# A change to a kernel

A Trainium2 kernel in raw Bass. Each change is traced through the code before it is run; then its result is given, and at the end why.

## The inputs

From the reference program:

~~~python
D_MODEL = 1024
BATCH = 1
SEQ = 1024
DEPTH = 1
EPS = 1e-6
RWKV_HEADS = 8
RWKV_HEAD_DIM = 64
D_RWKV = RWKV_HEADS * RWKV_HEAD_DIM
DECAY_LORA = 64
AAA_LORA = 64
GATE_LORA = 128
LN_X_EPS = 64e-5
MLA_HEADS = 8
QK_NOPE_DIM = 64
QK_ROPE_DIM = 32
QK_HEAD_DIM = QK_NOPE_DIM + QK_ROPE_DIM
V_HEAD_DIM = 64
D_MLA = MLA_HEADS * V_HEAD_DIM
Q_LORA = 256
KV_LORA = 128
ROPE_THETA = 10000.0
Q_BLOCK = 128
RWKV_COLS = 3 * D_RWKV + DECAY_LORA + AAA_LORA + GATE_LORA
MLA_COLS = Q_LORA + KV_LORA + QK_ROPE_DIM
N_BRANCHES = 2
D_IN = RWKV_COLS + MLA_COLS + N_BRANCHES * D_MODEL
D_BRANCH = 512
N_GROUPS = 4
EXPERTS_PER_GROUP = 8
N_EXPERTS = N_GROUPS * EXPERTS_PER_GROUP
TOP_K = 2
D_EXPERT = 256
kernel_name = "hybrid_rwkv7_mla_hmoe_adaln_block"
~~~

The reference program's inputs, by name, type and shape:

~~~text
x: float32 [1, 1024, 1024]
c: float32 [1, 1024]
positions: int32 [1, 1024]
w_ada: float32 [1, 1024, 6144]
b_ada: float32 [1, 6144]
g_norm_mix: float32 [1, 1024]
w_in: float32 [1, 1024, 4256]
mu_shift: float32 [1, 1792]
w0: float32 [1, 512]
w_decay_up: float32 [1, 64, 512]
a0: float32 [1, 512]
w_a_up: float32 [1, 64, 512]
w_g_up: float32 [1, 128, 512]
k_k: float32 [1, 512]
k_a: float32 [1, 512]
r_k: float32 [1, 8, 64]
ln_x_w: float32 [1, 512]
ln_x_b: float32 [1, 512]
g_q_a: float32 [1, 256]
w_uq: float32 [1, 256, 768]
g_kv_a: float32 [1, 128]
w_ukv: float32 [1, 128, 1024]
q_norm: float32 [1, 96]
k_norm: float32 [1, 96]
w_branch: float32 [1, 2, 512, 1024]
w_out: float32 [1, 1024, 1024]
g_norm_ffn: float32 [1, 1024]
w_router_group: float32 [1, 1024, 4]
b_router_group: float32 [1, 4]
w_router_expert: float32 [1, 1024, 32]
b_router_expert: float32 [1, 32]
w_e_gate: float32 [1, 32, 1024, 256]
w_e_up: float32 [1, 32, 1024, 256]
w_e_down: float32 [1, 32, 256, 1024]
~~~

## The kernel

This version passes the check below. Parts that the changes do not touch are left out, as marked.

~~~python
import math
from contextlib import ExitStack, contextmanager
import numpy as np
import concourse.bass as bass
from concourse import mybir
P = 128
D = 1024
SEQ = 1024
KD = D // P
NT = SEQ // P
EPS = 1e-6
HEADS = 8
N = 64
D_RWKV = HEADS * N
CT = D_RWKV // P
# ... lines 16 to 28 left out
CHUNK = 64
# ... lines 30 to 120 left out
def build(nc, x, c, w_ada, b_ada, g_norm_mix, g_norm_ffn, w_decay_up, w_a_up, w_g_up, g_q_a, w_uq, g_kv_a,
# ... lines 122 to 132 left out
    with ctx:
        def sb(st, name, shape, dt=f32):
# ... lines 135 to 162 left out
        ps = ctx.enter_context(nc.psum_tensor("ps", [P, 8, 512], f32))
# ... lines 164 to 180 left out
        def C(name):
            a, b = CONST[name]
            return cst[:, a:b]
# ... lines 184 to 190 left out
        class Rows:
# ... lines 192 to 201 left out
            def load_bias(self, sp):
                for j, part in enumerate(QUARTERS):
                    sp.dma_start(self.row[part], b_ada[:, self.cols(j)].broadcast_to([32, 512])).then_inc(self.b_in, 16)
# ... lines 205 to 212 left out
            def products(self, pe, k):
                if k == 0:
                    pe.wait_ge(self.rep_s, 1)
                pe.wait_ge(self.w_in[k % NW], 16 * (k // NW + 1))
                for j, part in enumerate(QUARTERS):
                    m = nc.tensor.matmul(ps[part, self.bank], self.crep[:, k], self.wbuf[:, k % NW, j],
                                         start=(k == 0), stop=(k == KD - 1))
                m.then_inc(self.mm, 1)
# ... lines 221 to 224 left out
            def store(self, sp, count):
                sp.wait_ge(self.done, count)
                for j, part in enumerate(QUARTERS):
                    sp.dma_start(mod_dram[:, self.cols(j)], self.row[part.start:part.start + 1]).then_inc(self.out, 16)
# ... lines 229 to 283 left out
        with phase() as st:
            hh = sb(st, "hh", [P, KD, SEQ], f32r)
# ... lines 286 to 304 left out
            with nc.Block() as block:
# ... lines 306 to 333 left out
                def _(act):
# ... lines 335 to 337 left out
                    def mla_out(t):
                        act.wait_ge(mla_mm, t + 1)
                        nc.scalar.activation(zm[:, t], ps[:, 4 + t % 2, 0:MLA_COLS], ACT.Copy).then_inc(mla_ev, 1)
# ... lines 341 to 349 left out
                    for t in range(NT):
# ... lines 351 to 353 left out
                        for g in range(2):
                            act.wait_ge(tr, 2 * t + g + 1)
                            ks = slice(4 * g, 4 * g + 4)
                            got = ps[:, 2 * (t % 2) + g].rearrange("p (a b) -> p a b", a=4)
                            nc.scalar.activation(stage[:, t % 2, ks], got, ACT.Copy)
                            high_part(hh[:, ks, t * P:(t + 1) * P], got).then_inc(h_hi, 1)
# ... lines 360 to 373 left out
                    def column_tile(i, b):
                        act.wait_ge(z_mm, 2 * i + (b + 1))
                        nc.scalar.activation(zT[:, bass.ds(2 * i + b, 1), 1:SEQ + 1],
                                             ps[:, 2 * b:2 * b + 2].rearrange("p a n -> p (a n)").unsqueeze(1),
                                             ACT.Copy).then_inc(z_ev, 1)
# ... lines 379 to 385 left out
                def _(dve):
# ... lines 387 to 390 left out
                    def tile_low(t):
                        dve.wait_ge(h_hi, 2 * t + 2)
                        cols = slice(t * P, (t + 1) * P)
                        low_part(hl[:, :, cols], stage[:, t % 2], hh[:, :, cols]).then_inc(h_lo, 1)
                    for half in range(2):
                        cols = slice(4 * half, 4 * half + 4)
                        dve.wait_ge(ssq, 4 * half + 4)
                        nc.vector.tensor_scalar(rs[:, cols], ss[:, cols], 1.0 / D, EPS, ALU.mult, ALU.add)\
                          .then_inc(rstd, 1)
                        dve.wait_ge(root, half + 1)
                        nc.vector.reciprocal(rs[:, cols], rs[:, cols]).then_inc(rstd, 1)
                        dve.wait_ge(rstd, 2 * half + 2)
# ... lines 403 to 435 left out
                def _(pe):
# ... lines 437 to 461 left out
                    def column_tile(b):
                        for n in range(2):
                            at = slice(n * 512, (n + 1) * 512)
# ... lines 465 to 576 left out
        with phase() as st:
# ... lines 578 to 583 left out
            nb = sb(st, "nb", [P, 2, HEADS, 2, N])
            mats = sb(st, "mats", [P, 2, HEADS, 4, CHUNK])
            off = sb(st, "off", [P, 2, 4, CHUNK])
            xx = sb(st, "xx", [P, HEADS, CHUNK])
            inverses = sb(st, "inverses", [P, 3, HEADS, CHUNK])
            wu = sb(st, "wu", [P, HEADS, 2, N])
            pt = sb(st, "pt", [P, CT, P])
            mt = sb(st, "mt", [P, 2, CT, N])
            rk = sb(st, "rk", [P, CT, P])
            S = sb(st, "S", [P, 2, CT, N])
            dg1 = sb(st, "dg1", [P, 2, CT, N])
            headrk = zT[:, WA, 0:CT * P].rearrange("p (c n) -> p c n", c=CT)
            dg = (zT[:, WA, 512:1024].rearrange("p (h c n) -> p h c n", c=CT, h=2), dg1[:])
            bk = (bd, ex[:, 1])
            ends = (ce, ex[:, 3])
            def nr(j):
                return factors[:, 0:2 + j % 2:1 + j % 2].rearrange("p a c n -> p c a n")
            def tt(j):
                return inverses[:, 0:2 + j % 2:1 + j % 2].rearrange("p a h n -> p h a n")
# ... lines 603 to 610 stand in the diff
            assert PER["off"] == 2 * NL
            def head(h):
                return h // 2, slice(64 * (h % 2), 64 * (h % 2) + 64)
            def chunks_first(ap):
# ... lines 615 to 622 stand in the diff
                return slice(j * P, (j + 1) * P), slice(j * P + 1, (j + 1) * P + 1)
            PERIODS = range(-1, NT + 1)
            def inv(j):
                return 0 <= j < NT
            def step(n):
                return 0 <= n < NT
            with nc.Block() as block:
                @block.gpsimd
                def _(pool):
                    def wait(name, j, n):
                        pool.wait_ge(sm[name], j * PER[name] + n)
# ... lines 634 to 647 left out
                    def decays(n):
                        wait("ex", n, 2)
                        if n >= 2:
                            wait("mp_ev", n - 2, 1)
                        for ch in range(2):
                            end = ex[:, 0, :, (ch + 1) * CHUNK - 1:(ch + 1) * CHUNK]
                            nc.gpsimd.tensor_tensor(dg[n % 2][:, ch], C("id64").unsqueeze(1).broadcast_to([P, CT, N]),
                                                    end.broadcast_to([P, CT, N]), ALU.mult).then_inc(sm["dg"], 1)
                    def inner_blocks(n):
                        for g in range(2):
                            hs = slice(4 * g, 4 * g + 4)
                            wait("pair_ev", n, 2 * g + 2)
                            if n >= 2:
                                wait("wu", n - 2, g + 1)
                            nc.gpsimd.tensor_tensor(tt(n)[:, hs, 1], mats[:, n % 2, hs, 0],
                                                    C("up1").unsqueeze(1).broadcast_to([P, 4, CHUNK]), ALU.mult)\
                              .then_inc(sm["t0"], 1)
                            wait("t0", n, 2 * g + 1)
                            nc.gpsimd.tensor_tensor(tt(n)[:, hs, 1], tt(n)[:, hs, 1],
                                                    C("id64").unsqueeze(1).broadcast_to([P, 4, CHUNK]), ALU.add)\
                              .then_inc(sm["t0"], 1)
                    def outer_blocks(n, l):
# ... lines 670 to 678 stand in the diff
                    prepare(0)
                    for j in PERIODS:
                        n = j + 1
                        if inv(j):
                            outer_blocks(j, 1)
                        if step(n):
                            chunk_ends(n)
                        if inv(j):
                            outer_blocks(j, 2)
                        if step(n):
# ... lines 689 to 698 left out
                def _(act):
                    def wait(name, j, n):
                        act.wait_ge(sm[name], j * PER[name] + n)
                    def exponentials(n):
                        wait("pre", n, 2)
                        if n:
                            wait("pair", n - 1, 2)
                        nc.scalar.activation(ex[:, 2:4], ex[:, 2:4], ACT.Exp, scale=DECAY).then_inc(sm["ex"], 1)
# ... lines 707 to 722 stand in the diff
                        nc.scalar.activation(S[:, 1 - ch].rearrange("p c n -> p (c n)"), ps[:, AB[ch], 0:CT * N],
                                             ACT.Copy).then_inc(sm["st_ev"], 1)
                    def token_rows(n, i, ready, count, bank, done):
                        wait(ready, n, count)
                        nc.scalar.activation(tok[:, n % 2, i].rearrange("p c n -> p (c n)"), ps[:, bank], ACT.Copy)\
                           .then_inc(sm[done], 1)
                    for j in PERIODS:
                        n, q = j + 1, j - 1
                        if inv(j):
                            first_inverse(j)
                            wait("bv", j, 1)
                            nc.scalar.activation(nb[:, j % 2, :, 1], ps[:, EB[1]].rearrange("p (h n) -> p h n", n=N),
                                                 ACT.Copy).then_inc(sm["bv_ev"], 1)
# ... lines 736 to 741 left out
                        if step(n):
                            token_rows(n, 2, "trv", 1, EB[0], "tokv")
                            wait("trn", n, 1)
                            nc.scalar.activation(nb[:, n % 2, :, 0], ps[:, EB[0]].rearrange("p (h n) -> p h n", n=N),
                                                 ACT.Copy).then_inc(sm["nb"], 1)
                            token_rows(n, 0, "trc", 1, EB[1], "tokc")
                        if inv(j):
                            half_products(j, 3)
                        if step(q):
                            state(q, 0)
                        if step(n):
                            token_rows(n, 1, "trc", 2, EB[0], "tokc")
# ... lines 754 to 769 stand in the diff
                        dve.wait_ge(sm[name], j * PER[name] + n)
                    nc.vector.memset(S[:], 0.0).then_inc(init, 1)
                    for c_ in range(CT):
                        nc.vector.tensor_scalar(headrk[:, c_], C("heads"), PC("r_k", c_), None, ALU.mult)\
                          .then_inc(init, 1)
                    def scans(n):
                        if n:
                            wait("mul", n - 1, 4)
# ... lines 778 to 789 left out
                    def row_factors(n):
# ... lines 791 to 795 left out
                        if n >= 2:
                            wait("mp_ev", n - 2, 2)
# ... lines 798 to 805 left out
                    def bonus(n):
# ... lines 807 to 809 left out
                        nc.vector.tensor_tensor(v, v,
                                                ps[:, EB[1]].rearrange("p (c n) -> p c n", c=CT), ALU.mult)\
                          .then_inc(sm["bon_ev"], 1)
                    def masks(n, g):
                        wait("pair", n, g + 1)
                        for hp in range(2):
                            nc.vector.tensor_tensor(by_parity(n)[:, hp, 2 * g:2 * g + 2],
                                                    ps[:, EB[hp]].rearrange("p (c m) -> p c m", c=2),
# ... lines 818 to 829 stand in the diff
                        both = ps[:, AB[0]:AB[1] + 1]
                        nc.vector.tensor_tensor(mt[:].rearrange("p a c n -> p a (c n)"), both[:, :, 0:CT * N],
                                                dg[q % 2].rearrange("p a c n -> p a (c n)"), ALU.add)\
                          .then_inc(sm["mp_ev"], 1)
                        nc.vector.tensor_tensor(chunks_first(pt[:]),
                                                both[:, :, CT * N:].rearrange("p a (c n) -> p a c n", c=CT),
                                                chunks_first(nr(q)[:, :, 1]), ALU.add).then_inc(sm["mp_ev"], 1)
                    scans(0)
# ... lines 838 to 866 left out
                def _(pe):
                    def wait(name, j, n):
                        pe.wait_ge(sm[name], j * PER[name] + n)
# ... lines 870 to 874 left out
                    def value_rows(n):
                        if n:
                            wait("pair_ev", n - 1, 3)
                        four_transposes(EB[0], zT[:, V0:V0 + CT, tokens_of(n)[1]], "trv")
                    def bonus(n):
                        wait("rk", n, 1)
                        if n:
                            wait("bv_ev", n - 1, 1)
# ... lines 883 to 890 left out
                    def end_rows(n, i):
                        wait("ce", n, i + 1)
                        if i:
                            wait("nb", n, 1)
# ... lines 895 to 897 left out
                    def pair_products(n, g):
                        if g == 0:
                            wait("mul", n, 4)
                            wait("tokc", n, 2)
                        else:
                            wait("pair_ev", n, 2)
                        for c_ in (2 * g, 2 * g + 1):
                            for i, src in enumerate(bk):
                                for hp in range(2):
                                    half = slice(64 * hp, 64 * hp + 64)
                                    for rows in CHROWS:
                                        at = (c_ % 2) * 4 * CHUNK + i * 2 * CHUNK
                                        m = nc.tensor.matmul(
                                            ps[rows, EB[hp], at:at + 2 * CHUNK].rearrange("p (a n) -> p a n", a=2),
                                            src[half, c_, rows], nr(n)[half, c_, :, rows], start=True, stop=True)
                        m.then_inc(sm["pair"], 1)
                    def value_sums(n):
                        wait("pair_ev", n, 4)
                        for h in range(HEADS):
                            for rows in CHROWS:
                                m = nc.tensor.matmul(ps[rows, EB[1], h * N:(h + 1) * N], mats[rows, n % 2, h, 2],
# ... lines 919 to 969 stand in the diff
                    def transitions(q):
                        wait("wu_ev", q, 2)
                        if q:
                            wait("st_ev", q - 1, 2)
                        for c_ in range(CT):
                            for ch, rows in enumerate(CHROWS):
                                for h in (2 * c_, 2 * c_ + 1):
                                    half = head(h)[1]
                                    nc.tensor.matmul(ps[half, AB[ch], c_ * N:(c_ + 1) * N], wu[rows, h, 0],
                                                     tok_rows(q, 0, h)[rows], start=True, stop=True)
                        for c_ in range(CT):
                            for ch, rows in enumerate(CHROWS):
                                for h in (2 * c_, 2 * c_ + 1):
                                    half = head(h)[1]
# ... lines 984 to 1005 stand in the diff
                        for c_ in range(CT):
                            at = slice(c_ * N, (c_ + 1) * N)
                            for ch, rows in enumerate(CHROWS):
                                for h in (2 * c_, 2 * c_ + 1):
                                    half = head(h)[1]
                                    if part == 0:
                                        nc.tensor.matmul(ps[half, AB[ch], at], tok_rows(q, 0, h)[rows], wu[rows, h, 1],
                                                         start=(c_ == 0), stop=False, skip_group_check=True)
                                    else:
                                        m = nc.tensor.matmul(ps[half, AB[ch], at], tok_rows(q, 1, h)[rows],
                                                             tok_rows(q, 2, h)[rows], start=False, stop=False,
                                                             skip_group_check=True)
                        if part:
                            m.then_inc(sm["si"], 1)
                    def state(q, ch):
                        if ch:
                            wait("st_ev", q, 1)
                        else:
                            wait("si", q, 1)
                        for h in range(HEADS):
                            c_, half = head(h)
# ... lines 1027 to 1042 stand in the diff
                            first_inverse(j)
                        if step(q):
                            transitions(q)
                        if inv(j):
                            half_products(j, 0)
                        if step(q):
                            inner_outputs(q, 0)
                        if inv(j):
                            products(j, 0)
                        if step(q):
# ... lines 1053 to 1066 left out
                        if inv(j):
                            products(j, 2)
                        if step(n):
                            key_rows(n)
                            end_rows(n, 0)
                        if inv(j):
                            half_products(j, 3)
                        if step(q):
                            state(q, 0)
                        if step(n):
                            end_rows(n, 1)
                        if inv(j):
# ... lines 1079 to 1095 stand in the diff
                            value_sums(n)
        kst.close()
        with phase() as st:
            wg = sb(st, "wg", [P, D_RWKV])
            yc = sb(st, "yc", [P, NT, D_RWKV])
            sq = sb(st, "sq4", [P, 2, D_RWKV])
            mean = sb(st, "mean", [P, NT * HEADS])
            var = sb(st, "var", [P, NT * HEADS])
            part = sb(st, "part", [P, 2, CT, P])
# ... lines 1105 to 1222 left out
        with ExitStack() as st5:
            qkT = sb(st5, "qkT", [P, QK, SEQ])
            vv = sb(st5, "vv", [P, NT, HEADS, N])
            with phase() as st:
# ... lines 1227 to 1251 left out
                with nc.Block() as block:
# ... lines 1253 to 1268 left out
                    def _(pool):
# ... lines 1270 to 1276 left out
                        def rope_keys(t):
                            if t >= QB:
                                pool.wait_ge(trq, 4 * (t - QB + 1))
                            nc.gpsimd.tensor_copy(
                                qk[:, t % QB, HEADS:, N:QKD],
                                zm[:, t, Q_LORA + KV_LORA:].unsqueeze(1).broadcast_to([P, HEADS, ROPE])).then_inc(pe_ev, 1)
# ... lines 1283 to 1290 left out
                    def _(act):
# ... lines 1292 to 1305 left out
                        def latents_out(t):
                            act.wait_ge(trl, t + 1)
                            nc.scalar.activation(znT[:, t % 2].rearrange("p a n -> p (a n)"), ps[:, t % 2, 0:3 * P],
                                                 ACT.Copy).then_inc(trl_ev, 1)
                        def queries_out(t):
# ... lines 1311 to 1313 left out
                            nc.scalar.activation(qk[:, t % QB, 0:HEADS].rearrange("p (a h) n -> p a (h n)", a=2),
                                                 ps[:, 2:4, 0:4 * QKD], ACT.Copy).then_inc(q_ev, 1)
# ... lines 1316 to 1321 left out
                        def values_out(t):
                            kv = ps[:, 4:6].rearrange("p a n -> p (a n)").rearrange("p (h n) -> p h n", n=P)
                            nc.scalar.activation(vv[:, t], kv[:, :, N:P], ACT.Copy).then_inc(v_ev, 1)
# ... lines 1325 to 1345 left out
                    def _(dve):
# ... lines 1347 to 1379 left out
                        def keys_out(t):
# ... lines 1381 to 1384 left out
                            nc.vector.tensor_copy(qk[:, t % QB, HEADS:, 0:N], kv[:, :, 0:N]).then_inc(k_ev, 1)
# ... lines 1386 to 1473 left out
            with phase() as st:
# ... lines 1475 to 1486 left out
                with nc.Block() as block:
# ... lines 1488 to 1495 left out
                    def _(pe):
                        def scores(n):
# ... lines 1498 to 1506 left out
                            at = (i % 4) * P
                            o = ps[:, bank + i // 4, at:at + P]
                            nc.tensor.matmul(o, q, kT_[:, i * P:(i + 1) * P], start=True, stop=False)
                            nc.tensor.matmul(o, C("ident"), C("causal"), start=False, stop=True).then_inc(s_mm, 1)
# ... lines 1511 to 1549 left out
                    def _(act):
                        for n, (h, i) in enumerate(items):
# ... lines 1552 to 1558 left out
                            if i >= 4:
# ... lines 1560 to 1562 left out
                                nc.scalar.activation(pT[:, n % 2, 4:i + 1].rearrange("p k n -> p (k n)"),
                                                     ps[:, 5, 0:(i - 3) * P], ACT.Copy).then_inc(tp_a, 1)
# ... lines 1565 to 1603 left out
        with phase() as st:
# ... lines 1605 to 1612 left out
            hh, hl = hs[:, 0], hs[:, 1]
# ... lines 1614 to 1628 left out
            with nc.Block() as block:
# ... lines 1630 to 1651 left out
                def _(pe):
                    def gate_tile(i, br, first):
# ... lines 1654 to 1656 left out
                        for k in range(KD):
# ... lines 1658 to 1660 left out
                            for n in range(2):
                                at = slice(n * 512, (n + 1) * 512)
# ... lines 1663 to 1670 left out
                    def branch_tile(i, b, first):
                        pe.wait_ge(w_lo, 2 * i + (b + 1 + N_GATES))
                        for br, mov in enumerate(((yh, yl), (vh, v_lo7))):
# ... lines 1674 to 1679 left out
                            for n in range(2):
                                at = slice(n * 512, (n + 1) * 512)
# ... lines 1682 to 1692 left out
                    for t in range(NT):
# ... lines 1694 to 1696 left out
                        for k in range(KD):
# ... lines 1698 to 1700 left out
                            for n in range(2):
                                at = slice(n * 512, (n + 1) * 512)
# ... lines 1703 to 1706 left out
                def _(act):
# ... lines 1708 to 1711 left out
                    for j in range(KD // PIECE):
                        rows = slice(PIECE * j, PIECE * (j + 1))
                        act.wait_ge(h_in[j], 16)
                        high_part(hh[:, rows], hraw[:, 1, rows]).then_inc(h_hi, 1)
# ... lines 1716 to 1751 left out
                def _(dve):
# ... lines 1753 to 1756 left out
                    for j in range(KD // PIECE):
                        rows = slice(PIECE * j, PIECE * (j + 1))
                        dve.wait_ge(h_hi, j + 1)
                        low_part(hl[:, rows], hraw[:, 1, rows], hh[:, rows]).then_inc(h_lo, 1)
# ... lines 1761 to 1811 left out
        with phase() as st:
# ... lines 1813 to 1841 left out
            with nc.Block() as block:
# ... lines 1843 to 1872 left out
                def _(act):
# ... lines 1874 to 1879 left out
                    for t in range(NT):
                        for g in range(2):
# ... lines 1882 to 1884 left out
                            nc.scalar.activation(h2T[:, t % 2, 4 * g:4 * g + 4].rearrange("p a b -> p (a b)"),
                                                 ps[:, 2 * (t % 2) + g], ACT.Copy).then_inc(tr_ev, 1)
# ... lines 1887 to 1977 left out
                def _(pe):
# ... lines 1979 to 2001 left out
                    nc.tensor.matmul(ps[:, 6, 0:NT * NE], C("before"), sel, start=True, stop=True)
                    nc.tensor.matmul(ps[:, 7, 0:NT * NE], C("ones"), sel, start=True, stop=True).then_inc(mm8, 1)
        xst.close()
        with phase() as st:
# ... lines 2006 to 2015 left out
            gt_in, xt_s, xt_ev, gmm, sg_s, hid_mid, hid_s, ht, ht_ev, dmm, y_ev, stored, listed = sems(
# ... lines 2017 to 2023 left out
            GB = (2, 3, 5)
            def steps(eng):
                return eng.value_load(table[0:1, NBLK + 1:NBLK + 2], min_val=1, max_val=NBLK // B)
            with nc.Block() as block:
# ... lines 2028 to 2059 left out
                def _(pe):
# ... lines 2061 to 2063 left out
                    def row_transposes(m, b, count):
# ... lines 2065 to 2067 left out
                        for g in range(2):
                            for j in range(4):
                                last = nc.tensor.transpose(ps[:, g, j * P:(j + 1) * P], rows[:, 4 * g + j], C("ident"))
                            last.then_inc(xt_s, 1)
                    def hidden_transposes(i, b):
# ... lines 2073 to 2076 left out
                        for k in range(2):
                            last = nc.tensor.transpose(ps[:, 4, k * P:(k + 1) * P], hrows[:, k], C("ident"))
                        last.then_inc(ht, 1)
                    def gate_up(i, b, ks):
# ... lines 2081 to 2085 left out
                        for k in ks:
                            last = nc.tensor.matmul(ps[:, GB[b]], xT[:, b, k], gu[:, b, :, k],
                                                    start=(k == 0), stop=(k == KD - 1))
                        if KD - 1 in ks:
                            last.then_inc(gmm, 1)
                    def down(i, b, c_):
# ... lines 2092 to 2095 left out
                        pe.wait_ge(y_ev, 2 * m + (c_ - 1 + FREE))
                        for k in range(2):
                            last = nc.tensor.matmul(ps[:, 6 + c_], hidT[:, b, k], dn[:, b, k, c_ * 512:(c_ + 1) * 512],
# ... lines 2099 to 2190 left out
            rows = sb(st, "rows", [P, 2 * NT, D])
# ... lines 2192 to 2236 left out
~~~

## The check

Each version is built for the chip and then run in the instruction-level simulator with its race detector on. The run must end, and the outputs must be finite and agree with the reference within bounds. A version can fail by a data race, a semaphore race, a deadlock, NaN or inf, wrong values, a read of memory that it has not written, or a refusal by the build. The simulator fills memory that was never written with NaN and refuses most reads of bytes that still belong to an earlier tile.

## Change 1, to the kernel above

~~~diff
--- before.py
+++ after.py
@@ -603,8 +603,9 @@
             def tok_rows(j, i, h):
                 return tok[:, j % 2, i, h // 2, 64 * (h % 2):64 * (h % 2) + 64]
             PER = dict(cum=4, pre=2, ex=3, rk=1, mul=4, ce=2, dg=2, trv=1, bon=1, trn=1, trc=2, tokv=1, bon_ev=1,
-                       nb=1, tokc=2, pair=2, pair_ev=4, bv=1, bv_ev=1, t0=4, t0_mm=2, t0_ev=2, off=10, x=10, x_ev=10,
-                       t=10, t_ev=10, wu=2, wu_ev=2, yi=1, si=1, mp=1, mp_ev=2, st=2, st_ev=2, y=1, y_ev=1)
+                       nb=1, tokc=2, pair=2, pair_ev=4, bv=1, bv_ev=1, t0=4, t0_mm=1, t0_ev=2, off=10, x=5, x_ev=10,
+                       t=5, t_ev=8, u=5, u_ev=6, wu=2, wu_ev=2, si=1, mp=1, mp_ev=2, st=2, st_ev=2, yd=1, y=1,
+                       y_ev=1)
             sm = {n: sem(st, "r_" + n) for n in PER}
             init = sem(st, "r_init")
             NL = len(LEVELS)
@@ -615,8 +616,12 @@
                 return ap.rearrange("p c (h n) -> p h c n", n=CHUNK)
             def chunks(ap):
                 return ap.rearrange("p c (h n) -> p (c h) n", n=CHUNK)
-            IB, AB, YB, EB = (0, 1), (2, 3), (4, 5), (6, 7)
+            IB, UB, AB, YB, EB = (0, 1), 2, (3, 4), 5, (6, 7)
             CHROWS = (slice(0, CHUNK), slice(CHUNK, P))
+            def lie(h, ch):
+                return CHROWS[ch ^ (h % 2)]
+            def of_parity(ap, hp):
+                return ap.rearrange("p (c two) n -> p two c n", two=2)[:, hp]
             def by_parity(j):
                 return mats[:, j % 2].rearrange("p (c two) k n -> p two c (k n)", two=2)
             def tokens_of(j):
@@ -670,9 +675,9 @@
                         a = CONST["offt"][0] + l * CHUNK
                         for g in range(2):
                             if l:
-                                wait("x", n, 2 * (l - 1) + g + 1)
+                                wait("x", n, l)
                             elif n:
-                                wait("x", n - 1, 2 * (NL - 1) + g + 1)
+                                wait("x", n - 1, NL)
                             nc.gpsimd.tensor_tensor(off[:, g], mats[:, n % 2, 4 * g:4 * g + 4, 0],
                                                     cst[:, a:a + CHUNK].unsqueeze(1).broadcast_to([P, 4, CHUNK]), ALU.mult)\
                               .then_inc(sm["off"], 1)
@@ -707,16 +712,15 @@
                         nc.scalar.activation(ex[:, 0], cum[:], ACT.Exp, scale=DECAY).then_inc(sm["ex"], 1)
                         nc.scalar.activation(ex[:, 1], cum[:], ACT.Exp, scale=-DECAY).then_inc(sm["ex"], 1)
                     def first_inverse(j):
-                        for g in range(2):
-                            wait("t0_mm", j, g + 1)
-                            nc.scalar.activation(tt(j)[:, 4 * g:4 * g + 4, 0],
-                                                 ps[:, IB[g], 0:4 * CHUNK].rearrange("p (h n) -> p h n", n=CHUNK),
-                                                 ACT.Copy).then_inc(sm["t0_ev"], 1)
+                        wait("t0_mm", j, 1)
+                        nc.scalar.activation(tt(j)[:, :, 0], ps[:, UB].rearrange("p (h n) -> p h n", n=CHUNK), ACT.Copy)                           .then_inc(sm["t0_ev"], 1)
+                        nc.scalar.activation(of_parity(tt(j)[:, :, 1], 1),
+                                             ps[:, IB[1], 0:4 * CHUNK].rearrange("p (h n) -> p h n", n=CHUNK), ACT.Copy)                           .then_inc(sm["t0_ev"], 1)
                     def half_products(j, l):
-                        for g in range(2):
-                            wait("x", j, 2 * l + g + 1)
-                            nc.scalar.activation(xx[:, 4 * g:4 * g + 4],
-                                                 ps[:, IB[g], 0:4 * CHUNK].rearrange("p (h n) -> p h n", n=CHUNK),
+                        wait("x", j, l + 1)
+                        for hp in range(2):
+                            nc.scalar.activation(of_parity(xx[:], hp),
+                                                 ps[:, IB[hp], 0:4 * CHUNK].rearrange("p (h n) -> p h n", n=CHUNK),
                                                  ACT.Copy).then_inc(sm["x_ev"], 1)
                     def state(q, ch):
                         wait("st", q, ch + 1)
@@ -754,16 +758,16 @@
                         if inv(j):
                             half_products(j, 4)
                         if step(q):
-                            state(q, 1)
                             wait("y", q, 1)
                             nc.scalar.activation(yrow[:, q].rearrange("p (c h n) -> p h c n", c=CT, n=N),
-                                                 ps[:, YB[0]:YB[1] + 1, 0:CT * N].rearrange("p h (c n) -> p h c n", c=CT),
+                                                 ps[:, YB].rearrange("p (h c n) -> p h c n", h=2, c=CT),
                                                  ACT.Copy).then_inc(sm["y_ev"], 1)
+                            state(q, 1)
                         if inv(j):
                             for g in range(2):
                                 wait("wu", j, g + 1)
                                 nc.scalar.activation(wu[:, 4 * g:4 * g + 4].rearrange("p h a n -> p (h a n)"),
-                                                     ps[:, IB[g]], ACT.Copy).then_inc(sm["wu_ev"], 1)
+                                                     ps[:, (UB, IB[0])[g]], ACT.Copy).then_inc(sm["wu_ev"], 1)
                 @block.vector
                 def _(dve):
                     def wait(name, j, n):
@@ -818,12 +822,21 @@
                                                     C("mask4").unsqueeze(1).broadcast_to([P, 2, 4 * CHUNK]),
                                                     ALU.mult).then_inc(sm["pair_ev"], 1)
                     def inverse(j, l):
-                        for g in range(2):
-                            wait("t", j, 2 * l + g + 1)
-                            ks = slice(0, 2) if l < NL - 1 else slice(1, 2)
-                            now = tt(j)[:, 4 * g:4 * g + 4, ks]
-                            add = ps[:, IB[g]].rearrange("p (h a n) -> p h a n", h=4, a=2)[:, :, ks]
-                            nc.vector.tensor_tensor(now, now, add, ALU.add).then_inc(sm["t_ev"], 1)
+                        if l < NL - 1:
+                            wait("t", j, l + 1)
+                            for hp in range(2):
+                                now = of_parity(tt(j)[:, :, 0], hp)
+                                nc.vector.tensor_tensor(now, now, ps[:, IB[hp], 0:4 * CHUNK]
+                                                        .rearrange("p (h n) -> p h n", n=CHUNK), ALU.add)                                  .then_inc(sm["t_ev"], 1)
+                            wait("u", j, l + 1)
+                            now = tt(j)[:, :, 1]
+                            nc.vector.tensor_tensor(now, now, ps[:, UB].rearrange("p (h n) -> p h n", n=CHUNK), ALU.add)                              .then_inc(sm["u_ev"], 1)
+                        else:
+                            wait("u", j, NL)
+                            last = [ps[:, b, 0:4 * CHUNK].rearrange("p (h n) -> p h n", n=CHUNK) for b in IB]
+                            now = of_parity(tt(j)[:, :, 1], 0)
+                            nc.vector.tensor_tensor(now, now, last[0], ALU.add).then_inc(sm["u_ev"], 1)
+                            nc.vector.tensor_copy(of_parity(tt(j)[:, :, 1], 1), last[1]).then_inc(sm["u_ev"], 1)
                     def transitions(q):
                         wait("mp", q, 1)
                         wait("dg", q, 2)
@@ -919,51 +932,63 @@
                                                      tok_rows(n, 2, h)[rows], start=True, stop=True)
                         m.then_inc(sm["bv"], 1)
                     def first_inverse(j):
-                        for g in range(2):
-                            wait("t0", j, 2 * g + 2)
-                            if j:
-                                wait("wu_ev", j - 1, g + 1)
-                            for h in range(4):
-                                for rows in CHROWS:
-                                    m = nc.tensor.matmul(ps[rows, IB[g], h * CHUNK:(h + 1) * CHUNK],
-                                                         tt(j)[rows, 4 * g + h, 1], C("id64")[rows],
+                        wait("t0", j, 4)
+                        if j:
+                            wait("wu_ev", j - 1, 2)
+                            wait("u_ev", j - 1, 6)
+                        for h in range(HEADS):
+                            for rows in CHROWS:
+                                nc.tensor.matmul(ps[rows, UB, h * CHUNK:(h + 1) * CHUNK], tt(j)[rows, h, 1],
+                                                 C("id64")[rows], start=True, stop=True)
+                            if h % 2:
+                                for ch, rows in enumerate(CHROWS):
+                                    m = nc.tensor.matmul(ps[lie(h, ch), IB[1], h // 2 * CHUNK:(h // 2 + 1) * CHUNK],
+                                                         C("id64")[rows], tt(j)[rows, h, 1], start=True, stop=True)
+                        m.then_inc(sm["t0_mm"], 1)
+                    def half_products(j, l):
+                        if l == 0:
+                            wait("t0_ev", j, 2)
+                        else:
+                            wait("t_ev", j, 2 * l)
+                        wait("off", j, 2 * l + 2)
+                        for h in range(HEADS):
+                            for ch, rows in enumerate(CHROWS):
+                                m = nc.tensor.matmul(ps[lie(h, ch), IB[h % 2], h // 2 * CHUNK:(h // 2 + 1) * CHUNK],
+                                                     off[rows, h // 4, h % 4], tt(j)[rows, h, 0], start=True, stop=True)
+                        m.then_inc(sm["x"], 1)
+                    def products(j, l):
+                        wait("x_ev", j, 2 * l + 2)
+                        if l:
+                            wait("u_ev", j, l)
+                        if l < NL - 1:
+                            for h in range(HEADS):
+                                for ch, rows in enumerate(CHROWS):
+                                    at = lie(h, ch)
+                                    m = nc.tensor.matmul(ps[rows, IB[h % 2], h // 2 * CHUNK:(h // 2 + 1) * CHUNK],
+                                                         tt(j)[at, h, 1], xx[at, h], start=True, stop=True)
+                            m.then_inc(sm["t"], 1)
+                            for h in range(HEADS):
+                                for at in CHROWS:
+                                    m = nc.tensor.matmul(ps[at, UB, h * CHUNK:(h + 1) * CHUNK], xx[at, h], tt(j)[at, h, 1],
                                                          start=True, stop=True)
-                            m.then_inc(sm["t0_mm"], 1)
-                    def half_products(j, l):
-                        for g in range(2):
-                            if l == 0:
-                                wait("t0_ev", j, g + 1)
-                            else:
-                                wait("t_ev", j, 2 * (l - 1) + g + 1)
-                            wait("off", j, 2 * l + g + 1)
-                            for h in range(4):
-                                for rows in CHROWS:
-                                    m = nc.tensor.matmul(ps[rows, IB[g], h * CHUNK:(h + 1) * CHUNK],
-                                                         off[rows, g, h], tt(j)[rows, 4 * g + h, 0],
-                                                         start=True, stop=True)
-                            m.then_inc(sm["x"], 1)
-                    def products(j, l):
-                        for g in range(2):
-                            wait("x_ev", j, 2 * l + g + 1)
-                            for h in range(4):
-                                o = ps[:, IB[g], h * 2 * CHUNK:(h + 1) * 2 * CHUNK]
-                                hh = 4 * g + h
-                                if l < NL - 1:
-                                    for rows in CHROWS:
-                                        nc.tensor.matmul(o[rows, 0:CHUNK], tt(j)[rows, hh, 1], xx[rows, hh],
-                                                         start=True, stop=True)
-                                for rows in CHROWS:
-                                    m = nc.tensor.matmul(o[rows, CHUNK:], xx[rows, hh], tt(j)[rows, hh, 1],
-                                                         start=True, stop=True)
-                            m.then_inc(sm["t"], 1)
+                        else:
+                            for h in range(HEADS):
+                                for ch, rows in enumerate(CHROWS):
+                                    at = lie(h, ch)
+                                    o = ps[rows, IB[h % 2], h // 2 * CHUNK:(h // 2 + 1) * CHUNK]
+                                    m = nc.tensor.matmul(o, xx[at, h], tt(j)[at, h, 1], start=True, stop=(h % 2 == 0))
+                                    if h % 2:
+                                        m = nc.tensor.matmul(o, C("id64")[at], tt(j)[at, h, 1], start=False, stop=True)
+                        m.then_inc(sm["u"], 1)
                     def solved(j):
                         wait("nb", j, 1)
                         wait("bv_ev", j, 1)
+                        wait("u_ev", j, 6)
                         for g in range(2):
-                            wait("t_ev", j, 2 * (NL - 1) + g + 1)
                             for h in range(4):
                                 for rows in CHROWS:
-                                    m = nc.tensor.matmul(ps[rows, IB[g], h * P:(h + 1) * P], tt(j)[rows, 4 * g + h, 1],
+                                    m = nc.tensor.matmul(ps[rows, (UB, IB[0])[g], h * P:(h + 1) * P],
+                                                         tt(j)[rows, 4 * g + h, 1],
                                                          nb[rows, j % 2, 4 * g + h].rearrange("p a n -> p (a n)"),
                                                          start=True, stop=True)
                             m.then_inc(sm["wu"], 1)
@@ -984,22 +1009,22 @@
                                     m = nc.tensor.matmul(ps[half, AB[ch], CT * N + c_ * CHUNK:CT * N + (c_ + 1) * CHUNK],
                                                          wu[rows, h, 0], mats[rows, q % 2, h, 1], start=True, stop=True)
                         m.then_inc(sm["mp"], 1)
+                    def out_cols(h):
+                        at = (h % 2 * CT + h // 2) * N
+                        return slice(at, at + N)
                     def inner_outputs(q, part):
                         if part == 0 and q:
                             wait("y_ev", q - 1, 1)
                         for h in range(HEADS):
                             c_ = h // 2
-                            at = slice(c_ * N, (c_ + 1) * N)
+                            at = out_cols(h)
                             for rows in CHROWS:
                                 if part == 0:
-                                    nc.tensor.matmul(ps[rows, YB[h % 2], at], mats[rows, q % 2, h, 1], wu[rows, h, 1],
-                                                     start=(c_ == 0), stop=False, skip_group_check=True)
+                                    nc.tensor.matmul(ps[rows, YB, at], mats[rows, q % 2, h, 1], wu[rows, h, 1],
+                                                     start=(h == 0), stop=False, skip_group_check=True)
                                 else:
-                                    m = nc.tensor.matmul(ps[rows, YB[h % 2], at], mats[rows, q % 2, h, 3],
-                                                         tok_rows(q, 2, h)[rows], start=False, stop=False,
-                                                         skip_group_check=True)
-                        if part:
-                            m.then_inc(sm["yi"], 1)
+                                    nc.tensor.matmul(ps[rows, YB, at], mats[rows, q % 2, h, 3], tok_rows(q, 2, h)[rows],
+                                                     start=False, stop=False, skip_group_check=True)
                     def state_inputs(q, part):
                         if part == 0:
                             wait("mp_ev", q, 2)
@@ -1027,16 +1052,19 @@
                             m = nc.tensor.matmul(ps[half, AB[ch], c_ * N:(c_ + 1) * N], mt[half, ch, c_], S[half, ch, c_],
                                                  start=False, stop=(c_ == CT - 1), skip_group_check=True)
                         m.then_inc(sm["st"], 1)
-                    def state_outputs(q, ch):
-                        rows = CHROWS[ch]
-                        if ch == 0:
-                            wait("yi", q, 1)
-                        for h in range(HEADS):
-                            c_, half = head(h)
-                            m = nc.tensor.matmul(ps[rows, YB[h % 2], c_ * N:(c_ + 1) * N], pt[half, c_, rows],
-                                                 S[half, ch, c_], start=False, stop=(c_ == CT - 1), skip_group_check=True)
-                        if ch:
-                            m.then_inc(sm["y"], 1)
+                    def state_outputs(q):
+                        wait("st_ev", q, 1)
+                        for swap in range(2):
+                            if swap:
+                                wait("yd", q, 1)
+                            for c_ in range(CT):
+                                for hp in range(2):
+                                    ch = hp ^ swap
+                                    rows, half = CHROWS[ch], CHROWS[hp]
+                                    m = nc.tensor.matmul(ps[rows, YB, out_cols(2 * c_ + hp)], pt[half, c_, rows],
+                                                         S[half, ch, c_], start=False, stop=(c_ == CT - 1 and swap == 1),
+                                                         skip_group_check=True)
+                            m.then_inc(sm[("yd", "y")[swap]], 1)
                     for j in PERIODS:
                         n, q = j + 1, j - 1
                         if inv(j):
@@ -1079,17 +1107,15 @@
                             products(j, 3)
                         if step(n):
                             pair_products(n, 0)
+                        if inv(j):
+                            half_products(j, 4)
                         if step(q):
-                            state_outputs(q, 0)
+                            state_outputs(q)
                             state(q, 1)
-                        if inv(j):
-                            half_products(j, 4)
                         if step(n):
                             pair_products(n, 1)
                         if inv(j):
                             products(j, 4)
-                        if step(q):
-                            state_outputs(q, 1)
                         if inv(j):
                             solved(j)
                         if step(n):
~~~

### Trace

1. The hunks in order.
- `PER`: `t0_mm` 1, `x` 5, `t` 5, `t_ev` 8; new `u` 5, `u_ev` 6, `yd` 1; `yi` removed.
- Banks: `IB`=(0,1), `UB`=2, `AB`=(3,4), `YB`=5, `EB`=(6,7); new `lie`, `of_parity`.
- Pool `outer_blocks`: waits on `x` recounted.
- ACT `first_inverse`, `half_products`: new banks, parity views of `tt`, `xx`.
- ACT loop: `yrow` copy from bank 5 moved before `state(q, 1)`; `wu` read from `(UB, IB[0])`.
- DVE `inverse`: slots 0 and 1 of `tt` handled apart, with `t` and `u`.
- PE `first_inverse`, `half_products`, `products`, `solved`: new layout and waits.
- PE `inner_outputs`: one bank `YB`, `out_cols`, `start=(h == 0)`.
- PE `state_outputs`: both chunks in one call, new `yd`.
- PE loop reordered.

2. Do the counts per period match `PER`? The assert `PER["off"] == 2 * NL` gives NL=5.
- `x`: one increment per `half_products`, 5.
- `x_ev`: 2×5=10. `t_ev`: 2×4=8. `u`: 5. `u_ev`: 4+2=6. `t0_mm`: 1. `t0_ev`: 2. `yd`, `y`: 1 each.
- `t`: `m.then_inc(sm["t"], 1)` sits inside `if l < NL - 1:`, so it fires for l=0..3 only. That is 4 per period, while `PER` says `t=5`. The passing code incremented `t` at every level, 2×5=10 against `t=10`. The new constant is that value halved, but the last level no longer increments.

3. Following `t` by hand. DVE: `wait("t", j, l + 1)` is `wait_ge(sm["t"], j*5 + l + 1)`, for l<4.
- j=0: needs 1, 2, 3, 4. PE supplies 1, 2, 3, 4. All met; `t`=4 at the end of the period.
- j=1, l=0: DVE needs 5+1=6. PE `products(1, 0)` lifts `t` to 5.
- The next increment is in `products(1, 1)`. It opens with `wait("x_ev", j, 2 * l + 2)` = 14 and `wait("u_ev", j, l)` = 7.
- `x_ev` above 12 needs ACT `half_products(1, 1)`, which waits `x` ≥ 5+2=7. That comes from PE `half_products(1, 1)`, which waits `wait("t_ev", j, 2 * l)` = 8+2=10.
- `t_ev` stands at 8 after period 0. Values 9 and 10 come from DVE `inverse(1, 0)`, behind the wait for `t` ≥ 6. `u_ev`=7 comes from the same call.
- No other printed line increments `t`. Over the run it could reach 8×4=32, while j=7, l=3 asks 39.
DVE waits on PE, PE waits on DVE: a cycle at j=1 that no timing breaks.

4. What runs before that point is periods -1 and 0 and the start of period 1, so those accesses need a check. First, row tiles in one bank. The Trainium skill, "PSUM — Partial Sum Buffer", says two TensorE writes from different row tiles of one tiling mode into one bank × quadrant raise a collision.
- `first_inverse`, `UB`: operands at `rows`, output at `rows`; rows 0:64 write partitions 0:64 and rows 64:128 write 64:128. Disjoint.
- `IB[1]`, odd h: operands at `CHROWS[ch]`, output at `lie(h, ch)` = `CHROWS[ch ^ 1]`. Row tile 0 always writes partitions 64:128, row tile 64 always 0:64.
- `half_products`: bank 0 straight, bank 1 crossed, the same crossing as above.
- `products`, l<4: operands at `at = lie(h, ch)`, output at `rows`; bank 1 crossed again. `UB` straight.
- `solved`: `IB[0]` and `UB`, both straight, as their earlier writers. With g=1 moved from `IB[1]`, no straight write lands in that bank.
Each of banks 0, 1, 2 keeps one row tile per partition half.

5. Banks 0 to 2 across engines in period 0.
- ACT `first_inverse` waits `t0_mm` ≥ 1, set on the last matmul (h=7, ch=1). The Trainium skill, "TensorE: Matmul & The Clock Gate", states that matmuls end in program order, so one increment covers both banks.
- PE `half_products(0, 0)` writes banks 0, 1 after `t0_ev` ≥ 2, both ACT copies.
- ACT reads banks 0, 1 after `x` ≥ l+1. PE `products` overwrites them after `x_ev` ≥ 2l+2.
- DVE reads banks 0, 1 after `t` while PE writes `UB`: other banks. DVE updates slot 0 while PE reads slot 1; slot 1 is updated after `wait("u", j, l + 1)`.
- PE `products(j, l)` rewrites `UB` and reads slot 1 after `u_ev` ≥ l.
- ACT rewrites `xx` after `x` ≥ l+1; that `half_products` follows `products(l-1)` on PE, so its reads of `xx` have ended.
- `solved(0)` waits `u_ev` ≥ 6, covering DVE's last reads of banks 0, 1. `first_inverse(1)` waits `wu_ev` ≥ 2 and `u_ev` ≥ 6.
Every pair has its wait.

6. `tt(j)` slot 1, odd heads: Pool writes it (`t0` up to 4), PE reads after `wait("t0", j, 4)`, ACT overwrites after `t0_mm`. PE `products(0, 0)` reads it after `half_products(0, 0)` has waited for `t0_ev` ≥ 2. Shapes agree: `of_parity` gives [P,4,64] against 4×`CHUNK` columns. Each DVE `tensor_tensor` has one PSUM input.

7. Last level, odd h: `start=True, stop=False`, then `start=False` on the same `o`, issued back to back. No other `start=True` lies between them, so the bits set by the first matmul hold and the second adds. DVE copies `last[1]` rather than adding, which fits the identity term.

8. Pool `outer_blocks`: `off` is rewritten after `x` ≥ 5n+l, or `x` ≥ 5(n-1)+5 at l=0. That increment ends the `half_products` that read both groups. PE waits `off` ≥ 2l+2 before reading.

9. `YB`. `inner_outputs(0, 0)` stands before `products(1, 0)`, so it runs. `start=(h == 0)` fires for both `rows`, clearing all four quadrants; `out_cols` spans (h%2×4+h//2)×64, 0 to 512, disjoint, so later heads overwrite. `state_outputs(0)` stands after `products(1, 3)`, past the stall of step 3, and is never reached. On paper, swap 0 is straight and swap 1 crossed behind `wait("yd", q, 1)`. `wait("st_ev", q, 1)` covers `S[:, 1]`. The removed `yi` wait ordered PE against PE only; swap 0 keeps the row tiles of `inner_outputs`.

10. Parts of the engine loops (lines 689 to 698, 838 to 866, 1053 to 1066) are left out; steps 3 and 5 use only the printed waits inside the functions.

11. Weighing. Steps 4 to 9 show no unordered access, no bank conflict and no illegal operand before period 1. Step 3 gives a fault certain on every schedule: `t` gains 4 per period and is waited on at a stride of 5. The run should stall at `inverse(1, 0)` with `t`=5 against 6, with PE held at `t_ev` ≥ 10 and 8 reached. The forecast is a deadlock.

Verdict before the run: it deadlocks (chance of passing: 2 in 100).

### Result

The version deadlocked.

~~~text
DeadlockException: Deadlock detected!
simulate(): machine quiescent with 23 timeline(s) still parked — deadlock:
  core 0 I-1337: parked on SemWait { wait: SyncWait { sync_type: semaphore, id: 206, ant_name: Some("r_x"), wait_mode: sem_ge_imm, wait_value: Some(7), wait_reg: None }, receive_overhead_ns: 35 }
  core 0 I-1647: parked on SemWait { wait: SyncWait { sync_type: semaphore, id: 206, ant_name: Some("r_x"), wait_mode: sem_ge_imm, wait_value: Some(7), wait_reg: None }, receive_overhead_ns: 8 }
[cut]
~~~

## Trying a fix

Step 3 found it. Both printed lines park on `r_x` at 7, with `PER["x"]` 5: ACT's `half_products(1, 1)` asks 5+1+1 and Pool's `outer_blocks(1, 2)` asks 5+2. Upstream, DVE asks `t` 6 where 5 is reached. `PER["t"]` must be 4.

~~~diff
--- before.py
+++ after.py
@@ -605,5 +605,5 @@
             PER = dict(cum=4, pre=2, ex=3, rk=1, mul=4, ce=2, dg=2, trv=1, bon=1, trn=1, trc=2, tokv=1, bon_ev=1,
                        nb=1, tokc=2, pair=2, pair_ev=4, bv=1, bv_ev=1, t0=4, t0_mm=1, t0_ev=2, off=10, x=5, x_ev=10,
-                       t=5, t_ev=8, u=5, u_ev=6, wu=2, wu_ev=2, si=1, mp=1, mp_ev=2, st=2, st_ev=2, yd=1, y=1,
+                       t=4, t_ev=8, u=5, u_ev=6, wu=2, wu_ev=2, si=1, mp=1, mp_ev=2, st=2, st_ev=2, yd=1, y=1,
                        y_ev=1)
             sm = {n: sem(st, "r_" + n) for n in PER}
~~~

With `t=4`, DVE's `inverse(1, 0)` asks 5, which `products(1, 0)` supplies, and the last wait, at j=7, l=3, asks 32, the final total. The other changed counts match their increments. The new risk lies in code never reached before: `state_outputs`, with its `yd` crossing in bank `YB`, and the reordered loops. Their printed waits order them on paper, while left-out loop lines keep some doubt, so a pass is likely. Chance of passing: 88 in 100.

The patched version passed the check.

The run confirms that `t=4` ends the stall and that `yd`, `state_outputs` and the reordered loops pass the checker; the patched version was not run on a chip. The patch cures the fault and gives up nothing of the change. Incrementing `t` at the last level too would also match `t=5`. The printed messages show only the waits on `r_x`; the wait for `t` upstream of them is read from the code.

## Why change 1 failed

The rule that decides the case comes from the code: each wait asks `j * PER[name] + n`, so the stride in `PER` must equal the increments per period. The kernel before the change met it, with two increments of `t` at each of 5 levels against `t=10`. A chip would hang too (not run): the Trainium skill, "Debugging Trainium Hangs", names unsatisfiable semaphore waits as a cause of hangs.

The trace in hindsight. Steps 2 and 3 decided it and hold: the first counted the increments of `t`, the second closed the cycle at j=1. Step 2's counts per period rested partly on the left-out loop lines that step 10 listed; step 9's order of calls is printed. Step 10 was wrong that steps 3 and 5 use only the printed waits inside the functions: step 3's totals need one call per level in each period, and step 5 says that a `half_products` follows `products(l-1)` on PE, and some of those calls lie in left-out lines. The trace named no second fault, and none showed. The patched version passes with the banks and waits of steps 4 to 9 unchanged, which settles those for the checker only, including `state_outputs`, which the failing run did not reach.

To carry over. When a change moves a semaphore increment under a loop condition, recount its increments per period against the stride constant used in the waits, and run the second period by hand, since at j=0 the stride drops out.
